# A change to a kernel

A Trainium2 kernel in raw Bass. Each change is traced through the code before it is run; then its result is given, and at the end why.

## The inputs

From the reference program:

~~~python
D_MODEL = 1024
BATCH = 1
SEQ = 256
DEPTH = 1
CHUNK = 64
N_HEADS_A = 16
HEAD_A = D_MODEL // N_HEADS_A
WIDTH_A = N_HEADS_A * HEAD_A
D_DECAY_LORA = 64
D_AAA_LORA = 64
D_GATE_LORA = 160
GN_EPS = 64e-5
SPLITS_A = (WIDTH_A, WIDTH_A, WIDTH_A, D_DECAY_LORA, D_AAA_LORA, D_GATE_LORA)
COLS_A = sum(SPLITS_A)
GMLP_CHUNK = 2 * CHUNK
N_GROUPS_B = 8
GROUP_B = 128
WIDTH_B = N_GROUPS_B * GROUP_B
LN_EPS = 1e-5
N_BRANCHES = 2
IN_COLS = COLS_A + 2 * WIDTH_B + N_BRANCHES * D_MODEL
N_EXPERTS = 32
TOP_K = 4
D_FF_EXPERT = D_MODEL
SWIGLU_LIMIT = 7.0
SWIGLU_ALPHA = 1.702
MOE_BLOCK = 128
RMS_EPS = 1e-5
kernel_name = "hybrid_rwkv7_gmlp_gated_moe_block"
_drawn_inputs = setup_inputs
def setup_inputs(seed: int = 0) -> dict:
    key = jax.random.key(seed)
    ks = jax.random.split(key, 32)
    L, D = DEPTH, D_MODEL
    f32 = jnp.float32
    def nrm(k, shape, scale):
        return jax.random.normal(k, shape, f32) * scale
    return {
        "x": jax.random.normal(ks[0], (BATCH, SEQ, D), f32),
        "norm1_g": 1.0 + nrm(ks[1], (L, D), 0.05),
        "w_in": nrm(ks[2], (L, D, IN_COLS), D ** -0.5),
        "b_gate": nrm(ks[3], (L, N_BRANCHES * D), 0.1),
        "time_mix": jax.random.uniform(ks[4], (L, COLS_A), f32),
        "w_decay_up": nrm(ks[5], (L, D_DECAY_LORA, WIDTH_A), D_DECAY_LORA ** -0.5),
        "w0": jax.random.uniform(ks[6], (L, WIDTH_A), f32, minval=-5.0, maxval=-1.0),
        "a_up": nrm(ks[7], (L, D_AAA_LORA, WIDTH_A), D_AAA_LORA ** -0.5),
        "a0": nrm(ks[8], (L, WIDTH_A), 0.1),
        "g_up": nrm(ks[9], (L, D_GATE_LORA, WIDTH_A), D_GATE_LORA ** -0.5),
        "k_k": 0.85 + nrm(ks[10], (L, WIDTH_A), 0.05),
        "k_a": 1.0 + nrm(ks[11], (L, WIDTH_A), 0.05),
        "r_k": nrm(ks[12], (L, WIDTH_A), 0.1),
        "gn_w": 1.0 + nrm(ks[13], (L, WIDTH_A), 0.05),
        "gn_b": nrm(ks[14], (L, WIDTH_A), 0.02),
        "ln_v_g": 1.0 + nrm(ks[15], (L, WIDTH_B), 0.05),
        "ln_v_b": nrm(ks[16], (L, WIDTH_B), 0.02),
        "w_spatial": nrm(ks[17], (L, N_GROUPS_B, GMLP_CHUNK, GMLP_CHUNK), GMLP_CHUNK ** -0.5),
        "b_spatial": 1.0 + nrm(ks[18], (L, N_GROUPS_B, GMLP_CHUNK), 0.1),
        "w_out": nrm(ks[19], (L, D, D), D ** -0.5),
        "norm2_g": 1.0 + nrm(ks[20], (L, D), 0.05),
        "w_router": nrm(ks[21], (L, D, N_EXPERTS), D ** -0.5),
        "b_router": nrm(ks[22], (L, N_EXPERTS), 0.01),
        "w_gate_up": nrm(ks[23], (L, N_EXPERTS, D, 2 * D_FF_EXPERT), D ** -0.5),
        "b_gate_up": nrm(ks[24], (L, N_EXPERTS, 2 * D_FF_EXPERT), 0.02),
        "w_down": nrm(ks[25], (L, N_EXPERTS, D_FF_EXPERT, D), D_FF_EXPERT ** -0.5),
        "b_down": nrm(ks[26], (L, N_EXPERTS, D), 0.02),
        "norm_f_g": 1.0 + nrm(ks[27], (D,), 0.05),
    }
def setup_inputs(seed=0):
    import zlib
    import numpy as np
    out = dict(_drawn_inputs(seed))
    spreads = {}
    factors = {'a0': 2.706, 'gn_b': 3.046, 'ln_v_b': 4.28, 'b_gate_up': 5.598, 'b_down': 6.461}
    for name, (base, spread) in spreads.items():
        noise = np.random.default_rng([zlib.crc32(name.encode()), seed]).standard_normal(out[name].shape)
        drawn = base * np.exp(spread * noise) if base else spread * noise
        out[name] = __import__('jax').numpy.asarray(drawn.astype(out[name].dtype))
    for name, factor in factors.items():
        out[name] = (out[name] * factor).astype(out[name].dtype)
    return out
~~~

## The kernel

This version passes the check below. Parts that the changes do not touch are left out, as marked.

~~~python
import numpy as np
import concourse.bass as bass
from concourse import mybir
from contextlib import ExitStack
T, D = 256, 1024
P = 128
KT = D // P
TB = T // P
HEADS, HD = 16, 64
CH = 64
NCH = T // CH
PAIRS = HEADS * NCH
SYS = KT * NCH
LORA = 64
GLORA = 160
COLS_A = 3 * D + 2 * LORA + GLORA
# ... lines 17 to 19 left out
SLOTS = 64
KAPPA = float(np.exp(-0.5))
# ... lines 22 to 24 left out
for _name, _n in (("norm1", KT), ("mix_r", KT), ("mix_k", KT), ("mix_v", KT), ("mix_lora", 3),
                  ("w0", KT), ("a0", KT), ("k_k", KT), ("k_a", KT), ("r_k", KT),
                  ("b_ga", KT), ("b_gb", KT), ("gn_w", KT), ("gn_b", KT)):
# ... lines 28 to 32 left out
for _name, _n in (("vectors", HEAD), ("ident", P), ("before", P), ("ones", P), ("iota_slot", 2 * SLOTS), ("iota_exp", EXPERTS),
                  ("gmask", P), ("headones", P), ("causal", P), ("carry", T), ("half_ident", CH), ("centre", CH)):
# ... lines 35 to 39 left out
for c in range(KT):
    A_COLS += [(c * P, P), (2 * D + c * P, P)]
U0, V0, G0 = COLS_A, COLS_A + D, COLS_A + 2 * D
F_LOADS = [c0 + 2 * P * i for c0 in (U0, G0 + D, G0) for i in range(4)]
W_IN, W_IN_SIZE = {}, 0
for _kind, _cols in (("a", A_COLS), ("v", [(V0 + 512 * n, 512) for n in range(2)]), ("f", [(c0, 2 * P) for c0 in F_LOADS])):
# ... lines 46 to 61 stand in the diff
    v[:, VROWS:VROWS + KT] = norm2_g[0].reshape(2, P, 4).transpose(1, 0, 2).reshape(P, KT)
    return v
def constants(vectors):
    c = np.zeros((P, CST_W), np.float32)
    p = np.arange(P)[:, None]
    j = np.arange(P)[None, :]
    def put(name, a):
        at, n = CST[name]
# ... lines 70 to 72 left out
    s, t = p % CH, j % CH
    put("gmask", np.where(j < CH, s < t, s <= t))
    put("headones", p // HD == j // HD)
    put("before", p < j)
    put("ones", 1.0)
    put("causal", p <= j)
    put("carry", (np.arange(T)[None, :] % CH) != 0)
    put("iota_slot", 1.0 + (np.arange(2 * SLOTS) % SLOTS)[None, :])
    put("iota_exp", np.arange(EXPERTS)[None, :])
    put("half_ident", p % HD == np.arange(HD)[None, :])
    put("centre", (p % HD == np.arange(HD)[None, :]) - 1.0 / HD)
    return c
def build(nc, cst, x, xt, w_in, w_decay_up, a_up, g_up, ln_v_g, ln_v_b, w_spatial, b_spatial, w_out, w_router, b_router,
# ... lines 86 to 91 left out
    with ctx:
        KB = 1024
        BASE = 16512
        TOP = 229344
        def at(name, off, cols, dt=fp32, parts=P):
# ... lines 97 to 121 left out
        GB = at("GB", SREG + 48 * KB, SYS * P)
        VC = at("VC", VREG, NCH * KT * HD)
# ... lines 124 to 128 left out
        FRONT = QREG + 2304
# ... lines 130 to 136 left out
        zv = [m1.take(f"zv{b}", T) for b in range(2)]
# ... lines 138 to 140 left out
        qb = [m1.take(f"q{b}", T) for b in range(2)]
# ... lines 142 to 161 left out
        zs = [at(f"zs{b}", FRONT + 45 * KB + 2 * KB * b, KT * HD) for b in range(2)]
        rb = at("rb", FRONT + 49 * KB, KT * HD)
        ub = at("ub", FRONT + 51 * KB, KT * HD)
# ... lines 165 to 176 left out
        TAIL_PARTS = {PIECES - 3: 2, PIECES - 2: 2, PIECES - 1: 4}
# ... lines 178 to 206 left out
        def C(name, rows=slice(0, P)):
            a, n = CST[name]
            return cs_[rows, a:a + n]
# ... lines 210 to 213 left out
        ps = ctx.enter_context(nc.psum_tensor("ps", [P, 8 * 512], fp32))
        def bank(b, lo=0, n=512, parts=slice(0, P)):
            return ps[parts, 512 * b + lo:512 * b + lo + n]
        def sem(name):
            return ctx.enter_context(nc.semaphore(name))
        wa_full = [sem(f"wa_full{i}") for i in range(8)]
        names = ("act_ready aff_in at_done at_out b0_ready b_in bk_out bonus_done bv_ready cst_in csum_ready dec_ready "
                 "dvec_ready e_out eps_ready f_done f_out feat_ready fin_ready first_half ga_done ga_ready gate_made gate_ready "
                 "gb_used gc_ready gl_done gn_log gram_done gram_out gt_ps gt_ready gu_in gu_read h_ready head_in kaff_ready "
                 "kp_ready kr_ready lanes_done lanes_ld lanes_st late_in lg_done ln_mean ln_root ln_var lo_act mT_ready mT_rest "
                 "m_ready mask_ready mixed neg_max nf_in npass_ready nrm_done nrm_log nrm_out o_out og_ready oh_ready oht_done "
                 "oht_out ones_set out_done pieces_read plast_out pos_done pos_moved proj_done pv_done q_ready r_done r_out "
# ... lines 226 to 233 stand in the diff
        class Own:
            def __init__(self, eng):
                self.eng, self.n = eng, {}
            def __call__(self, name):
                self.n[name] = self.n.get(name, 0) + 1
                self.eng.wait_ge(sm[name], self.n[name])
# ... lines 240 to 253 left out
        FILL = [["b6 s2 s3", "s4 s5 b7", "s6 s7"], ["a0 a1", "a2", "a3"], ["a4 a5", "a6", "a7"], ["", "", ""]]
        def filler(q, gap, kinds="abs"):
            return [(w[0], int(w[1])) for w in FILL[q][gap].split() if w[0] in kinds]
# ... lines 257 to 266 left out
        def hrows(hh):
            return slice(HD * hh, HD * hh + HD)
# ... lines 269 to 278 left out
        AR_v, GK_v = (of_chunk[:, :, w, :].rearrange("p q (c n) -> p c q n", c=KT) for w in range(2))
        BK_v = of_chunk[:, :, 2, :].rearrange("p q (c w j) -> p c w q j", c=KT, w=2)
        GB_v = GB[:, :].rearrange("p (c q n) -> p c q n", c=KT, q=NCH)
        VC_v = VC[:, :].rearrange("p (q c i) -> p q c i", q=NCH, c=KT)
# ... lines 283 to 287 left out
        by_q = lambda a: a.rearrange("p (q t) -> p q t", q=NCH)
# ... lines 289 to 324 left out
        def _(sp):
# ... lines 326 to 329 left out
            sp.dma_start(xacc[:, 0:D], x[0, 0:P, :]).then_inc(sm["x_in"], 16)
            for i in range(2):
                sp.dma_start(xT0[:, i * half:(i + 1) * half], xt[:, i * half:(i + 1) * half]).then_inc(sm["turned_in"], 16)
# ... lines 333 to 351 left out
            def out_weights(*ks):
                for k in ks:
                    sp.wait_ge(sm["f_done"], 2 * (8 + k // 2) + 2)
                    sp.dma_start(unit((k + 4) % 8), w_out[0, k * P:(k + 1) * P, :]).then_inc(unit_sem("o", k), 16)
# ... lines 356 to 371 left out
            sp.wait_ge(sm["y_done"], 2)
            load_part(0, 0)
            out_weights(2, 3, 4, 5)
            sp.wait_ge(sm["y_done"], 3)
# ... lines 376 to 379 left out
            sp.wait_ge(sm["y_done"], NCH)
# ... lines 381 to 383 left out
            sp.wait_ge(sm["m_ready"], KT * NCH)
            load_part(2, 1)
            sp.wait_ge(sm["wo_half"], 1)
# ... lines 387 to 407 left out
            sp.dma_start(out[0, 0:P, :], xacc[:, 0:D]).then_inc(sm["stored"], 16)
            sp.wait_ge(sm["fin_ready"], 4)
            sp.dma_start(out[0, P:T, HALF:D], xacc[:, D + HALF:2 * D]).then_inc(sm["stored"], 16)
            sp.wait_ge(sm["stored"], 32)
        @block.gpsimd
        def _(pool):
            pool.wait_ge(sm["h_ready"], 1)
            pool.dma_start(upw[0:LORA, :], w_decay_up[0]).then_inc(sm["upw_in"], 16)
            pool.dma_start(upw[LORA:P, :], a_up[0]).then_inc(sm["upw_in"], 16)
            pool.wait_ge(sm["up_done"], KT)
            pool.dma_start(bsp[:, :], b_spatial[0].rearrange("g i -> (g i)").partition_broadcast(P)).then_inc(sm["aff_in"], 16)
            pool.wait_ge(sm["feat_ready"], KT)
            pool.dma_start(wsr[:, :], w_spatial).then_inc(sm["ws_in"], 16)
            pool.dma_start(lng[:, :], ln_v_g[0].partition_broadcast(P)).then_inc(sm["aff_in"], 16)
            pool.dma_start(lnb[:, :], ln_v_b[0].partition_broadcast(P)).then_inc(sm["aff_in"], 16)
            pool.wait_ge(sm["x_st"], 16)
            pool.dma_start(gu1[:, :], g_up[0, 0:P, :]).then_inc(sm["gu_in"], 16)
            pool.dma_start(gu2[:, :], g_up[0, P:GLORA, :]).then_inc(sm["gu_in"], 16)
            pool.wait_ge(sm["sp_out"], GROUPS)
            pool.wait_ge(sm["x21_out"], 2)
# ... lines 428 to 436 left out
        def _(act):
            act_ = S.activation
            own = Own(act)
            act.dma_start(xacc[:, D:2 * D], x[0, P:T, :]).then_inc(sm["x_rest_in"], 16)
            act.dma_start(cs_[:, 0:HEAD + P], cst[:, 0:HEAD + P]).then_inc(sm["head_in"], 16)
            act.wait_ge(sm["eps_ready"], 1)
            act_(small[:, 63:64], small[:, 60:61], ACT.Sqrt).then_inc(sm["xrms"], 1)
            own("xrms")
            act.wait_ge(sm["x_in"], 16)
            act_(xj[0][:, :], xacc[:, 0:D], ACT.Square, accum_out=small[:, 0:1]).then_inc(sm["sumsq"], 1)
            own("sumsq")
            for tb in range(TB):
                if tb:
                    act.wait_ge(sm["sumsq_rest"], 1)
                act_(small[:, 2 + tb:3 + tb], small[:, tb:tb + 1], ACT.Sqrt, scale=1.0 / D, bias=small[:, 60:61]).then_inc(sm["x_root"], 1)
            def unshifted(n, dst, rows=P):
# ... lines 453 to 456 left out
                act_(dst[r, :], proj_slot(n)[r, :], ACT.Identity, scale=dvec[r, m_:m_ + 1]).then_inc(sm["z_copied"], 1)
            def lora_sigmoids(c):
                act.wait_ge(sm["up_done"], c + 1)
                cols = slice(c * T, (c + 1) * T)
                act_(sw[:, cols], bank(2 + 2 * (c % 2), 0, T), ACT.Sigmoid, bias=vcol("w0", c)).then_inc(sm["up_sig"], 1)
                act_(sa[:, cols], bank(3 + 2 * (c % 2), 0, T), ACT.Sigmoid, bias=vcol("a0", c)).then_inc(sm["up_sig"], 1)
# ... lines 463 to 471 left out
            for c in range(KT):
# ... lines 473 to 477 left out
                act_(sqb[c % 2][:, :], zk[:, c * T:(c + 1) * T], ACT.Square, scale=vcol("k_k", c)).then_inc(sm["sq_ready"], 1)
            def log_norms(c0, c1):
                act.wait_ge(sm["nrm_out"], c1)
                act_(nk[:, c0 * T:c1 * T], nk[:, c0 * T:c1 * T], ACT.Ln).then_inc(sm["nrm_log"], 1)
                own("nrm_log")
            def inverse_norm(c):
                act_(nk[:, c * T:(c + 1) * T], nk[:, c * T:(c + 1) * T], ACT.Exp, scale=-0.5).then_inc(sm["rn_ready"], 1)
            log_norms(0, KT - 2)
            inverse_norm(0)
            def turned_copies(c):
                act.wait_ge(sm["tr_done"], c + 1)
                act_(BK_v[:, c, 0, :, :], by_q(bank(6, 0, T)), ACT.Copy).then_inc(sm["bk_out"], 1)
                act.wait_ge(sm["vc_done"], c + 1)
                act_(BK_v[:, c, 1, :, :], by_q(bank(7, 0, T)), ACT.Copy).then_inc(sm["vc_out"], 1)
                act_(VC_v[:, :, c, :], by_q(bank(7, T, T)), ACT.Copy).then_inc(sm["vc_out"], 1)
            for c in range(KT):
                b = c % 2
                if c == 0:
                    act.wait_ge(sm["up_sig"], 2 * KT)
                if c >= 2:
                    act.wait_ge(sm["kp_ready"], c - 1)
                act_(kaff[b][:, :], sa[:, c * T:(c + 1) * T], ACT.Identity, scale=vcol("k_a", c), bias=dvec[:, MIXES + c:MIXES + c + 1]).then_inc(sm["kaff_ready"], 1)
                if c >= 2:
                    act.wait_ge(sm["feat_ready"], c - 1)
                unshifted(RV + 2 * c, zr[b])
                act.wait_ge(sm["csum_ready"], c + 1)
                if c == 0:
                    act.wait_ge(sm["ones_set"], 2)
                act_(dec_at(b, 1), by_q(csum[:, :]), ACT.Exp, scale=-KAPPA).then_inc(sm["dec_ready"], 1)
                act_(inv[b][:, :], csum[:, :], ACT.Exp, scale=KAPPA).then_inc(sm["dec_ready"], 1)
                if c >= 2:
                    act.wait_ge(sm["vc_done"], c - 1)
                    act.wait_ge(sm["bv_ready"], c - 1)
                unshifted(RV + 2 * c + 1, zv[b])
                act.wait_ge(sm["dec_ready"], 2 * c + 1)
                act_(plast[:, c * NCH:(c + 1) * NCH], dec[b][:, CH:NCH * (CH + 1):CH + 1], ACT.Copy).then_inc(sm["plast_out"], 1)
                if c + 1 < KT:
                    inverse_norm(c + 1)
                if c == 1:
                    log_norms(KT - 2, KT)
                if c:
                    turned_copies(c - 1)
            def value_gelu(m_):
                n, tb = m_ // 2, m_ % 2
                act.wait_ge(sm["pv_done"], m_ + 1)
                act_(vsb[:, tb * D + 512 * n:tb * D + 512 * n + 512], bank(m_), ACT.Gelu, accum_out=small[:, 320 + 2 * n + tb:321 + 2 * n + tb]).then_inc(sm["v_out"], 1)
# ... lines 524 to 526 left out
            def gate_sigmoid(t):
# ... lines 528 to 531 left out
                act_((sgb if kind == "b" else sga)[c % 2][:, :], f_slot(t), ACT.Sigmoid, bias=vcol("b_gb" if kind == "b" else "b_ga", c)).then_inc(sm["f_out"], 1)
# ... lines 533 to 536 left out
            for hh in range(2):
                for k in range(2):
                    lo, l0 = HD * hh + 32 * k, 64 * hh + 32 * k
# ... lines 540 to 546 left out
            act.wait_ge(sm["wst_ready"], 1)
# ... lines 548 to 556 left out
            act.dma_start(scr_x.rearrange("l s t -> l (s t)"), xl[:, :]).then_inc(sm["x_st"], 16)
            u_gelu(4)
            act.wait_ge(sm["x_st"], 16)
            for hh in range(2):
                for k in range(2):
                    lo, l0 = HD * hh + 32 * k, 64 * hh + 32 * k
                    act.dma_start(GBs[lo:lo + 32, :, 32 * k:32 * k + 32], scr_x[l0:l0 + 32].rearrange("l s t -> s l t")).then_inc(sm["xt_in"], 16)
# ... lines 564 to 568 left out
            act.wait_ge(sm["w1_done"], 1)
            act_(xw[32:64, :], ps[32:64, 4 * 512:6 * 512], ACT.Copy).then_inc(sm["w1_out"], 1)
            gate_sigmoid(tile_no("b", 4))
            act.wait_ge(sm["x21_done"], 1)
            act_(GBs[0:32, :, 32:64], ps[0:32, 6 * 512:8 * 512].rearrange("p (s n) -> p s n", s=SYS), ACT.Copy).then_inc(sm["x21_out"], 1)
            gate_sigmoid(tile_no("b", 5))
            for q in range(NCH):
                act.wait_ge(sm["r_done"], q + 1)
                act_(rb[:, :], bank(4), ACT.Copy).then_inc(sm["r_out"], 1)
# ... lines 578 to 583 left out
                act.wait_ge(sm["y_done"], q + 1)
                act_(ysq[:, :], bank(7), ACT.Square).then_inc(sm["ysq_out"], 1)
                if q < NCH - 1:
                    act_(yn[q][:, :], bank(7), ACT.Copy).then_inc(sm["y_out"], 1)
                for kind, c in filler(q, 2, "ab"):
                    gate_sigmoid(tile_no(kind, c))
                act.wait_ge(sm["var_done"], q + 1)
                if q:
                    act.wait_ge(sm["yn_ready"], q)
                act_(rd[:, :], bank(3), ACT.Ln, scale=1.0 / HD, bias=small[:, 62:63]).then_inc(sm["gn_log"], 1)
                own("gn_log")
                act_(rd[:, :], rd[:, :], ACT.Exp, scale=-0.5).then_inc(sm["rd_ready"], 1)
            def x2_square(tb, half):
                act.wait_ge(sm["o_out"], 2 * tb + half + 1)
                act_(aT[:, :], x2p[:, tb * D + HALF * half:tb * D + HALF * (half + 1)], ACT.Square,
                     accum_out=small[:, 20 + 2 * tb + half:21 + 2 * tb + half]).then_inc(sm["sumsq"], 1)
                own("sumsq")
            def x2_root(tb):
                act.wait_ge(sm["ss_ready"], tb + 1)
                act_(small[:, 28 + tb:29 + tb], small[:, 21 + 2 * tb:22 + 2 * tb], ACT.Sqrt, scale=1.0 / D, bias=small[:, 26 + tb:27 + tb]).then_inc(sm["xrms"], 1)
# ... lines 604 to 613 left out
            act.wait_ge(sm["x2_ps"], 2)
            act_(mT_v[:, :, 0:P], ps[:, 4 * 512:6 * 512].rearrange("p (k t) -> p k t", k=KT), ACT.Copy).then_inc(sm["mT_ready"], 1)
            own("mT_ready")
            x2_square(1, 0)
            act.wait_ge(sm["x2_ps"], 3)
            act_(mT_v[:, 0:4, P:T], bank(4).rearrange("p (k t) -> p k t", k=4), ACT.Copy).then_inc(sm["mT_ready"], 1)
# ... lines 620 to 624 left out
            def last_slots_out(p):
                act.wait_ge(sm["pieces_read"], quarters_read(p, PIECES - 1))
                b, slots = dn_place(LAST)
                act_(slots[:, :], bank(b), ACT.Copy).then_inc(sm["ysl_out"], 1)
            def slots_out(p, e):
                act.wait_ge(sm["pieces_read"], quarters_read(p, dn_piece(e)))
                act_(ysl[:, :], bank(DN_BANK), ACT.Copy).then_inc(sm["ysl_out"], 1)
            def moe(p, read_count=None):
                if read_count is None:
                    last_slots_out(p - 1)
                for e in range(EXPERTS + 1):
                    if 2 <= e < EXPERTS:
                        slots_out(p, e - 2)
                    if e >= 1:
                        act.wait_ge(sm["oht_done"], after(p, e))
                        act_(oht[(e - 1) % 2][:, :], bank(MISC_BANK, 0, T), ACT.Copy).then_inc(sm["oht_out"], 1)
                        act.wait_ge(sm["at_done"], after(p, e))
                        b, turned = at_place(e - 1)
                        act_(turned[:, :], bank(b), ACT.Copy).then_inc(sm["at_out"], 1)
                    if e == EXPERTS:
                        slots_out(p, e - 2)
                    if e == WHOLE and read_count is not None:
                        act.wait_ge(sm["gt_ps"], TB)
                        act_(gt[64:96, :], bank(MISC_BANK, 0, T, slice(64, 96)), ACT.Copy).then_inc(sm["gt_ready"], 1)
# ... lines 649 to 654 left out
            act_(small[:, 63:64], small[:, 60:61], ACT.Sqrt).then_inc(sm["xrms"], 1)
# ... lines 656 to 658 left out
            for tb in range(TB):
                act.wait_ge(sm["sc_done"], done * TB + tb)
                act_(x2p[:, 0:D], ps[:, 2 * tb * 512:(2 * tb + 2) * 512], ACT.Square, accum_out=small[:, 20 + tb:21 + tb]).then_inc(sm["sumsq"], 1)
                own("sumsq")
                act_(small[:, 22 + tb:23 + tb], small[:, 20 + tb:21 + tb], ACT.Sqrt, scale=1.0 / D, bias=small[:, 60:61]).then_inc(sm["xrms"], 1)
                own("xrms")
            act.wait_ge(sm["fin_ready"], 3)
            act.dma_start(out[0, P:T, 0:HALF], xacc[:, D:D + HALF]).then_inc(sm["third_stored"], 16)
            act.wait_ge(sm["third_stored"], 16)
        @block.vector
        def _(dve):
# ... lines 670 to 674 left out
            for b in range(2):
                V.memset(dec[b][:, 0:NCH * (CH + 1):CH + 1], 1.0).then_inc(sm["ones_set"], 1)
            dve.wait_ge(sm["x_rest_in"], 16)
            V.scalar_tensor_tensor(xj[1][:, :], xacc[:, D:2 * D], 1.0, xacc[:, D:2 * D], MUL, MUL, accum_out=small[:, 1:2]).then_inc(sm["sumsq_rest"], 1)
            for tb in range(TB):
                dve.wait_ge(sm["x_root"], tb + 1)
                V.reciprocal(small[:, 4 + tb:5 + tb], small[:, 2 + tb:3 + tb]).then_inc(sm["rs_ready"], 1)
            dve.wait_ge(sm["head_in"], 16)
            dve.wait_ge(sm["turned_in"], 32)
            dve.wait_ge(sm["rs_ps"], TB)
            for k in range(KT):
                c_ = slice(k * T, (k + 1) * T)
                V.scalar_tensor_tensor(hT[:, c_], xT0[:, c_], vcol("norm1", k), bank(4, 0, T), MUL, MUL).then_inc(sm["h_ready"], 1)
# ... lines 688 to 691 left out
            def mix(n, dst, col, rows=P):
                dve.wait_ge(sm["z_copied"], n + 1)
# ... lines 694 to 704 left out
            def gram_evac(c):
                dve.wait_ge(sm["gram_done"], c + 1)
                for b_, dst in ((4, GB_v), (5, GK_v)):
                    V.tensor_tensor(dst[:, c, :, :], bank(b_).rearrange("p (q t) -> p q t", q=NCH),
                                    C("gmask").unsqueeze(1).to_broadcast([P, NCH, P]), MUL).then_inc(sm["gram_out"], 1)
            def bonus_values(c):
                dve.wait_ge(sm["bonus_done"], c + 1)
                V.tensor_tensor(XM_v[:, c, :], bank(3, 0, T), zv[c % 2][:, :], MUL).then_inc(sm["bv_ready"], 1)
            for c in range(KT):
# ... lines 714 to 722 left out
                V.tensor_tensor_scan(csum[:, :], C("carry"), sw[:, cols], 0.0, MUL, ADD).then_inc(sm["csum_ready"], 1)
# ... lines 724 to 728 left out
                V.scalar_tensor_tensor(kr[:, :], zk[:, cols], vcol("k_k", c), nk[:, cols], MUL, MUL).then_inc(sm["kr_ready"], 1)
                dve.wait_ge(sm["kp_ready"], c + 1)
                dve.wait_ge(sm["mixed"], RV + 2 * c + 1)
                if c >= 2:
                    dve.wait_ge(sm["bonus_done"], c - 1)
                V.scalar_tensor_tensor(qb[b][:, :], zr[b][:, :], vcol("r_k", c), kp[:, :], MUL, MUL).then_inc(sm["q_ready"], 1)
# ... lines 735 to 737 left out
                if c >= 2:
                    dve.wait_ge(sm["tr_done"], c - 1)
# ... lines 740 to 755 left out
            dve.wait_ge(sm["ws_in"], 16)
            V.tensor_tensor(by_g(wst), by_g(wsr), C("causal").unsqueeze(1).to_broadcast([P, GROUPS, P]), MUL).then_inc(sm["wst_ready"], 1)
            dve.wait_ge(sm["lanes_ld"], 16)
            for s in range(31):
# ... lines 760 to 768 left out
                if s == 12:
                    dve.wait_ge(sm["v_out"], 4)
                    link(V.tensor_tensor(small[:, 324:326], small[:, 320:322], small[:, 322:324], ADD))
                    V.tensor_scalar(small[:, 324:326], small[:, 324:326], -1.0 / D, None, MUL).then_inc(sm["ln_mean"], 2)
            def normed_values(tb):
# ... lines 774 to 776 left out
                V.tensor_tensor(v_, v_, lnb[:, :], ADD).then_inc(sm["vn_ready"], 1)
# ... lines 778 to 794 left out
                link(V.scalar_tensor_tensor(XM_v[:, c, :], XM_v[:, c, :], vcol("gn_b", c), GA_v[:, c, :], ADD, MUL))
# ... lines 796 to 798 left out
                V.tensor_scalar(GA_v[:, c, :], GA_v[:, c, :], vcol("gn_w", c), None, MUL).then_inc(sm["ga_ready"], 1)
# ... lines 800 to 807 left out
            dve.wait_ge(sm["xt_in"], 64)
            for lo in (0, HD):
                V.transpose(xw[lo:lo + 32, :].rearrange("s (q t) -> s q t", q=SYS), GBs[lo:lo + 32, :, 0:32]).then_inc(sm["x1_ready"], 1)
# ... lines 811 to 813 left out
            dve.wait_ge(sm["w1_done"], 1)
            V.tensor_copy(xw[96:128, :], ps[96:128, 4 * 512:6 * 512]).then_inc(sm["w1_out"], 1)
            gate_work("b", 2)
            gate_work("b", 3)
            dve.wait_ge(sm["x21_done"], 1)
            V.tensor_copy(GBs[64:96, :, 32:64], ps[64:96, 6 * 512:8 * 512].rearrange("p (s n) -> p s n", s=SYS)).then_inc(sm["x21_out"], 1)
# ... lines 820 to 834 left out
            def normalised(q):
                dve.wait_ge(sm["rd_ready"], q + 1)
                dve.wait_ge(sm["y_out"], q + 1)
                V.tensor_tensor(yn[q][:, :], yn[q][:, :], rd[:, :], MUL).then_inc(sm["yn_ready"], 1)
            def token_cols(q):
                return slice(q * CH, (q + 1) * CH)
            def merged(q, cs):
                dve.wait_ge(sm["yn_ready"], q + 1)
# ... lines 843 to 846 left out
            for q in range(NCH):
# ... lines 848 to 851 left out
                dve.wait_ge(sm["u_done"], q + 1)
                V.tensor_copy(ub[:, :], bank(5)).then_inc(sm["u_out"], 1)
# ... lines 854 to 868 left out
            dve.wait_ge(sm["y_done"], NCH)
            dve.wait_ge(sm["ysq_out"], NCH)
            link(V.tensor_tensor(by_c(t1[:, :]), by_c(bank(7)), GA_v[:, :, token_cols(last)], MUL))
            merged(2, slice(0, KT))
            dve.wait_ge(sm["rd_ready"], NCH)
# ... lines 874 to 881 left out
            def half_mean(tb):
                dve.wait_ge(sm["sumsq"], 2 * tb + 2)
                V.tensor_scalar(small[:, 26 + tb:27 + tb], small[:, 20 + 2 * tb:21 + 2 * tb], 1.0 / D, RMS_EPS, MUL, ADD).then_inc(sm["ss_ready"], 1)
            def inverse_rms(tb):
                dve.wait_ge(sm["xrms"], 2 + tb)
# ... lines 887 to 912 left out
            def slots_of(pair, tb):
                for i in range(2):
                    e = 2 * pair + i
                    col = tb * EXPERTS + e
                    c0 = tb * 2 * SLOTS + i * SLOTS
# ... lines 918 to 933 left out
            V.tensor_tensor(wr[:, :].rearrange("p (k n) -> p k n", k=KT), wr[:, :].rearrange("p (k n) -> p k n", k=KT),
                            vec[:, VROWS:VROWS + KT].unsqueeze(2).to_broadcast([P, KT, EXPERTS]), MUL).then_inc(sm["wr_ready"], 1)
# ... lines 936 to 939 left out
            dve.wait_ge(sm["x2_ps"], 4)
# ... lines 941 to 947 left out
            def gathered(p, pair, half, b):
                dve.wait_ge(sm["ga_done"], p * EXPERTS + 2 * pair + half + 1)
                r = VROWS + 4 * half
                V.tensor_tensor(by_k(xT[pair % 2])[:, 4 * half:4 * half + 4, :], by_k(bank(b)),
                                vec[:, r:r + 4].unsqueeze(2).to_broadcast([P, 4, 2 * SLOTS]), MUL).then_inc(sm["xt_out"], 1)
# ... lines 953 to 958 left out
            def moe(p, read_count=None):
# ... lines 960 to 972 left out
                for e in range(EXPERTS):
# ... lines 974 to 994 left out
                    V.scalar_tensor_tensor(uc[:, :], uc[:, :], 1.0, gc[:, :], ADD, MUL).then_inc(sm["ug_ready"], 1)
                    dve.wait_ge(sm["ug_ready"], after(p, e + 1))
# ... lines 997 to 1003 left out
            for tb in range(TB):
                dve.wait_ge(sm["xrms"], 5 + tb)
# ... lines 1006 to 1010 left out
        def _(pe):
# ... lines 1012 to 1018 left out
            def project(n):
# ... lines 1020 to 1027 left out
                elif n == RV + 2:
                    pe.wait_ge(sm["up_sig"], 2 * KT)
# ... lines 1030 to 1036 left out
            def lora_up(c):
                if c == 0:
                    pe.wait_ge(sm["lo_act"], 1)
                    pe.wait_ge(sm["upw_in"], 32)
                if c >= 2:
                    pe.wait_ge(sm["up_sig"], 2 * (c - 1))
                for b_, rows in ((2, slice(0, LORA)), (3, slice(LORA, P))):
                    last = mm(bank(b_ + 2 * (c % 2), 0, T), upw[rows, c * P:(c + 1) * P], zl[0][rows, :], start=True, stop=True)
                last.then_inc(sm["up_done"], 1)
            def key_norms(c):
# ... lines 1047 to 1051 left out
                mm(bank(6, 0, T), C("headones"), sqb[c % 2][:, :], start=True, stop=True).then_inc(sm["nrm_done"], 1)
            def products(c):
                b = c % 2
                part = lambda w, q, hh: bf[b][hrows(hh), w * T + q * CH:w * T + (q + 1) * CH]
# ... lines 1056 to 1058 left out
                for q in range(NCH):
                    for w in range(2):
                        for hh in range(2):
                            last = mm(bank(4 + w, q * P, P, hrows(hh if w == 0 else 1 - hh)), part(w, q, hh), AR_v[hrows(hh), c, q, :], start=True, stop=True)
                last.then_inc(sm["gram_done"], 1)
                if c:
                    pe.wait_ge(sm["bk_out"], c)
                    pe.wait_ge(sm["vc_out"], 2 * c)
                pe.wait_ge(sm["mixed"], RV + 2 * c + 2)
                for q in range(NCH):
                    for hh in range(2):
                        last = mm(bank(6, q * HD, HD, hrows(hh)), part(0, q, hh), C("half_ident", hrows(hh)), start=True, stop=True)
                        if q == NCH - 1 and hh == 1:
                            last.then_inc(sm["tr_done"], 1)
# ... lines 1073 to 1084 stand in the diff
            lora_up(1)
            for c in range(1, KT):
                project(KEYS + c)
                key_norms(c - 1)
                if c + 1 < KT:
                    lora_up(c + 1)
# ... lines 1091 to 1097 left out
            def value_chunk(m_):
# ... lines 1099 to 1102 left out
                elif m_ == 3:
# ... lines 1104 to 1108 left out
            def tile(t):
# ... lines 1110 to 1114 left out
                else:
                    pe.wait_ge(sm["v_out"], t + 1)
                wv = unit((2 * j + 4) % 8, 2).rearrange("p (k n) -> p k n", k=KT)
                for k in range(KT):
                    last = mm(f_slot(t), wv[:, k, P * (t % 2):P * (t % 2) + P], hv[:, k, :], start=k == 0, stop=k == KT - 1, skip_group_check=True)
                last.then_inc(sm["f_done"], 1)
            def with_x11():
                pe.wait_ge(sm["x1_ready"], 2)
                pe.wait_ge(sm["wst_ready"], 1)
                for s in range(SYS):
                    for lo in (0, HD):
                        last = mm(ps[lo + 32:lo + 64, 4 * 512 + 32 * s:4 * 512 + 32 * (s + 1)], GBs[lo:lo + 32, s, 32:64], xw[lo:lo + 32, 32 * s:32 * (s + 1)], start=True, stop=True)
                last.then_inc(sm["w1_done"], 1)
            def with_x22():
                pe.wait_ge(sm["w1_out"], 2)
                pe.wait_ge(sm["vc_out"], 2 * KT)
# ... lines 1131 to 1133 left out
                last.then_inc(sm["x21_done"], 1)
            def spatial(g):
                pe.wait_ge(sm["vn_ready"], 2)
# ... lines 1137 to 1167 left out
            of_head = lambda c: slice(c * HD, (c + 1) * HD)
            def at_once(*groups):
                for c in range(KT):
                    for one in groups:
                        for hh in range(2):
                            one(c, hh)
            def rows_of_values(q):
                if q:
                    pe.wait_ge(sm["r_out"], q)
                else:
                    pe.wait_ge(sm["w1_out"], 2)
                def one(c, hh):
                    m = mm(bank(4, c * HD, HD, hrows(hh)), GK_v[hrows(1 - hh), c, q, 0:CH], VC_v[hrows(1 - hh), q, c, :], start=c == 0, stop=q == 0, skip_group_check=True)
                    if (c, hh) == (KT - 1, 1):
                        m.then_inc(sm["rk_done" if q else "r_done"], 1)
                return one
            def rows_of_state(q):
                pe.wait_ge(sm["s_out"], q)
                pe.wait_ge(sm["rk_done"], q)
                def one(c, hh):
                    m = mm(bank(4, c * HD, HD, hrows(hh)), AR_v[hrows(hh), c, q, 0:CH], zs[q % 2][hrows(hh), of_head(c)], start=False, stop=True, skip_group_check=True)
# ... lines 1189 to 1191 left out
            def solved(q):
                pe.wait_ge(sm["r_out"], q + 1)
                if q:
                    pe.wait_ge(sm["u_out"], q)
                else:
                    pe.wait_ge(sm["x21_out"], 2)
                def one(c, hh):
                    m = mm(bank(5, c * HD, HD, hrows(hh)), GB_v[hrows(hh), c, q, 0:CH], rb[hrows(hh), of_head(c)], start=True, stop=True)
                    if (c, hh) == (KT - 1, 1):
                        m.then_inc(sm["u_done"], 1)
                return one
            def state_of_values(q):
                if q:
                    pe.wait_ge(sm["s_out"], q)
                else:
                    pe.wait_ge(sm["x21_out"], 2)
                def one(c, hh):
                    m = mm(bank(6, c * HD, HD, hrows(hh)), BK_v[hrows(1 - hh), c, 1, q, :], VC_v[hrows(1 - hh), q, c, :], start=c == 0, stop=False, skip_group_check=True)
                    if (c, hh) == (KT - 1, 1):
                        m.then_inc(sm["sk_done"], 1)
                return one
            def state_of_solved(q):
                pe.wait_ge(sm["u_out"], q + 1)
                pe.wait_ge(sm["sk_done"], q + 1)
                def one(c, hh):
                    m = mm(bank(6, c * HD, HD, hrows(hh)), BK_v[hrows(hh), c, 0, q, :], ub[hrows(hh), of_head(c)], start=False, stop=True, skip_group_check=True)
                    if (c, hh) == (KT - 1, 1):
                        m.then_inc(sm["s_done"], 1)
# ... lines 1220 to 1244 stand in the diff
            def variances(q):
                pe.wait_ge(sm["ysq_out"], q + 1)
                if q:
                    pe.wait_ge(sm["gn_log"], q)
                else:
                    pe.wait_ge(sm["sp_out"], GROUPS)
                mm(bank(3), C("headones"), ysq[:, :], start=True, stop=True).then_inc(sm["var_done"], 1)
# ... lines 1252 to 1261 left out
            def project_out(tb, half_, ks):
                for k in ks:
                    if tb == 0 and half_ == 0:
# ... lines 1265 to 1267 left out
                        elif k == 4:
                            pe.wait_ge(sm["m_ready"], 2 * KT)
                        pe.wait_ge(unit_sem("o", k), unit_filled("o", k))
                    elif tb:
                        pe.wait_ge(sm["m_ready"], KT * NCH)
                    last = mm(bank(2 * tb + half_), XM_v[:, k, tb * P:(tb + 1) * P], unit((k + 4) % 8)[:, 512 * half_:512 * half_ + 512], start=k == 0, stop=k == KT - 1, skip_group_check=True)
                if KT - 1 in ks:
                    last.then_inc(sm["out_done"], 1)
                elif tb and half_:
                    last.then_inc(sm["wo_half"], 1)
            last_chunk = NCH - 1
# ... lines 1279 to 1285 stand in the diff
                    at_once(rows_of_state(q))
                if q:
                    variances(q - 1)
                if q < last_chunk:
# ... lines 1290 to 1306 stand in the diff
            project_out(0, 1, range(KT))
            mv = mT[:, :].rearrange("p (k t) -> p k t", k=KT)
            def turn_x2(tb, half):
                pe.wait_ge(sm["o_out"], 2 * tb + half + 1)
                if tb:
                    pe.wait_ge(sm["mT_ready"], 1)
                for k in range(4 * half, 4 * half + 4):
                    last = tr(ps[:, 4 * 512 + k * P:4 * 512 + (k + 1) * P], x2p[:, tb * D + k * P:tb * D + (k + 1) * P], ident)
                last.then_inc(sm["x2_ps"], 1)
            def logits(tb):
                pe.wait_ge(sm["mT_ready"], tb + 1)
                pe.wait_ge(sm["wr_ready"], 1)
# ... lines 1319 to 1324 left out
            def residual(tb):
                pe.wait_ge(sm["o_out"], 2 * tb + 2)
                for half in range(2):
                    mm(bank(OUT_BANK + 2 * tb + half), ident, x2p[:, tb * D + HALF * half:tb * D + HALF * (half + 1)].rearrange("q (j p) -> q p j", j=4), start=False, stop=False, skip_group_check=True)
# ... lines 1329 to 1339 left out
            def down_bias():
                pe.wait_ge(sm["gt_ready"], 1)
                for tb in range(TB):
                    for half in range(2):
                        mm(bank(OUT_BANK + 2 * tb + half), gt[64:96, tb * P:(tb + 1) * P], bd[:, HALF * half:HALF * (half + 1)], start=False, stop=False, skip_group_check=True)
# ... lines 1345 to 1348 left out
            mm(bank(6, 96, EXPERTS), C("ones"), m0, start=True, stop=False, skip_group_check=True).then_inc(sm["pos_done"], 1)
            turn_x2(1, 1)
            logits(1)
            def last_positions():
                pe.wait_ge(sm["mask_ready"], 2)
                mm(bank(6, 96, EXPERTS), C("before"), m1_, start=False, stop=True, skip_group_check=True).then_inc(sm["pos_done"], 1)
# ... lines 1355 to 1379 left out
            def down(p, e, quarters=range(4)):
# ... lines 1381 to 1384 left out
                for quarter in quarters:
                    part, first = divmod(quarter * TAIL_PARTS.get(n, 1), 4)
                    if quarter == 0:
                        pe.wait_ge(ring_full[slot_of(n)], 16 * fill_of(p, n))
                    elif part and not first:
                        pe.wait_ge(part_full[n, part], 16 * (p + 1))
                    for r in (2 * quarter, 2 * quarter + 1):
                        c0 = r % 4 * P + r // 4 * SLOTS
# ... lines 1393 to 1403 left out
            def turn_acts(p, e):
                pe.wait_ge(sm["act_ready"], after(p, e + 1))
                if 0 < e < LAST:
                    pe.wait_ge(sm["ysl_out"], after(p, e))
# ... lines 1408 to 1411 left out
            def scatter(p, e, tbs=range(TB)):
                pe.wait_ge(sm["ysl_out"], after(p, e + 1))
# ... lines 1414 to 1422 left out
            def moe(p, read_count=None):
                first_pass = read_count is not None
                xt_of = lambda pair, half: p * EXPERTS + 2 * pair + half + 1
                if not first_pass:
                    pe.wait_ge(sm["ysl_out"], after(p, 0))
# ... lines 1428 to 1434 left out
                for e in range(EXPERTS):
# ... lines 1436 to 1438 left out
                    for k in range(KT):
                        if e % 2 == 0 and k % 4 == 0:
                            pe.wait_ge(sm["xt_out"], xt_of(e // 2, k // 4))
# ... lines 1442 to 1449 left out
                        if k == 2:
# ... lines 1451 to 1453 left out
                            if e:
                                if e % 2 == 0:
                                    pe.wait_ge(sm["xt_out"], xt_of(e // 2, 1))
                                elif gathering:
                                    pe.wait_ge(sm["xt_out"], xt_of(pair, 0))
# ... lines 1459 to 1466 left out
                        if first_pass and e == 2 and k == 0:
                            pe.wait_ge(sm["xt_out"], xt_of(1, 1))
                            mm(bank(MISC_BANK, 0, EXPERTS), C("ones"), m0, start=True, stop=False)
                            mm(bank(MISC_BANK, 0, EXPERTS), C("ones"), m1_, start=False, stop=True).then_inc(sm["pos_done"], 1)
# ... lines 1471 to 1492 left out
def kernel(**inputs):
    import numpy as _np
    import concourse.bacc as _bacc
    from concourse.bass_utils import run_bass_kernel_spmd as _run
    nc = _bacc.Bacc("TRN2", target_bir_lowering=False, num_devices=1)
    columns = ("norm1_g", "b_gate", "time_mix", "w0", "a0", "k_k", "k_a", "r_k", "gn_w", "gn_b", "norm2_g")
    inputs = {name: _np.asarray(a) for name, a in inputs.items()}
# ... lines 1500 to 1505 stand in the diff
    for name, a in arrays.items():
        args[name] = nc.dram_tensor(name, a.shape, mybir.dt.from_np(a.dtype), kind="ExternalInput").ap()
    out = nc.dram_tensor("out", (1, T, D), mybir.dt.float32, kind="ExternalOutput").ap()
    build(nc, out=out, **args)
    r = _run(nc, [arrays], core_ids=[0])
    return r.results[0]["out"]
~~~

## The check

Each version is built for the chip and then run in the instruction-level simulator with its race detector on. The run must end, and the outputs must be finite and agree with the reference within bounds. A version can fail by a data race, a semaphore race, a deadlock, NaN or inf, wrong values, a read of memory that it has not written, or a refusal by the build. The simulator fills memory that was never written with NaN and refuses most reads of bytes that still belong to an earlier tile. The race detector takes semaphore waits and drains, with what follows from them, as order. Queue order serves between TensorE's matmuls and transposes, except in the row-tile case below; on another engine it does not order a compute instruction's write after an earlier compute instruction's read, whatever the distance. It also counts as data races, when nothing orders them, two engines on one PSUM bank and 32-partition quadrant, reads included; two matmuls from different row tiles of one tiling mode into one bank and quadrant; and two Pool instructions in which different Q7 cores both read or both write the same 16 partitions, the cores being counted from each operand's start partition. A wait on an engine's compute instruction covers its earlier compute instructions. Most reads of SBUF or PSUM bytes last written under another tensor's name are refused, padding included.

## Change 1, to the kernel above

~~~diff
--- before.py
+++ after.py
@@ -46,16 +46,23 @@
     for _n, (_c0, _w) in enumerate(_cols):
         W_IN[_kind, _n] = (W_IN_SIZE, _c0, _w)
         W_IN_SIZE += D * _w
+def swapped(a, axis=-1):
+    a = np.moveaxis(np.asarray(a), axis, -1)
+    a = a.reshape(*a.shape[:-1], KT, 2, HD)[..., ::-1, :].reshape(a.shape)
+    return np.moveaxis(a, -1, axis)
 def projection_blocks(w):
     flat = np.empty(W_IN_SIZE, np.float32)
+    w = w.copy()
+    for c0 in (2 * D, U0, V0, G0, G0 + D):
+        w[:, c0:c0 + D] = swapped(w[:, c0:c0 + D])
     for at, c0, n in W_IN.values():
         flat[at:at + D * n].reshape(P, KT, n)[...] = w[:, c0:c0 + n].reshape(KT, P, n).transpose(1, 0, 2)
     return flat
 def feature_columns(norm1_g, b_gate, time_mix, w0, a0, k_k, k_a, r_k, gn_w, gn_b, norm2_g):
     mix = time_mix[0]
-    of = dict(norm1=norm1_g[0], mix_r=mix[0:D], mix_k=mix[D:2 * D], mix_v=mix[2 * D:3 * D], mix_lora=mix[3 * D:],
-              w0=w0[0], a0=a0[0], k_k=k_k[0], k_a=k_a[0], r_k=r_k[0], b_ga=b_gate[0, 0:D], b_gb=b_gate[0, D:2 * D],
-              gn_w=gn_w[0], gn_b=gn_b[0])
+    of = dict(norm1=norm1_g[0], mix_r=mix[0:D], mix_k=mix[D:2 * D], mix_v=swapped(mix[2 * D:3 * D]), mix_lora=mix[3 * D:],
+              w0=w0[0], a0=a0[0], k_k=k_k[0], k_a=k_a[0], r_k=r_k[0], b_ga=swapped(b_gate[0, 0:D]), b_gb=swapped(b_gate[0, D:2 * D]),
+              gn_w=swapped(gn_w[0]), gn_b=swapped(gn_b[0]))
     v = np.zeros((P, HEAD), np.float32)
     for name, (r, n) in VEC.items():
         v[:, r:r + n] = np.pad(of[name], (0, n * P - of[name].size)).reshape(n, P).T
@@ -226,8 +233,8 @@
                  "rd_ready rk_done rn_ready rs_ps rs_ready s_done s_out sc_done sig_done sk_done sp_done sp_out sq_ready "
                  "ss_ready stored sumsq sumsq_rest third_stored tr_done turned_in u_done u_out ug_ready up_done up_sig upw_in "
                  "v_out var_done vc_done vc_out vn_ready w1_done w1_out wo_half wr_ready ws_in wst_ready x1_ready x21_done "
-                 "x21_out x2_ps x_in x_rest_in x_root x_st xrms xt_in xt_out y_done y_out yk_done yn_ready ysl_out ysq_out "
-                 "z_copied ").split()
+                 "x21_out x2_ps x_in x_rest_in x_root x_st xrms xt_in xt_out y_done y_out yk_done yn_ready ys_done ysl_out "
+                 "ysq_out z_copied ").split()
         sm = {n: sem(n) for n in names}
         ring_full = [sem(f"ring_full{i}") for i in range(RING)]
         part_full = {(n, i): sem(f"part_full{i}_of_{n}") for n, parts in TAIL_PARTS.items() for i in range(1, parts)}
@@ -1073,12 +1080,14 @@
                         mm(bank(7, q * HD, HD, hrows(hh)), part(1, q, 1 - hh), C("half_ident", hrows(1 - hh)), start=True, stop=True)
                 for q in range(NCH):
                     for hh in range(2):
-                        last = mm(bank(7, T + q * HD, HD, hrows(1 - hh)), zv[b][hrows(hh), q * CH:(q + 1) * CH], C("centre", hrows(hh)), start=True, stop=True)
+                        last = mm(bank(7, T + q * HD, HD, hrows(hh)), zv[b][hrows(hh), q * CH:(q + 1) * CH], C("centre", hrows(hh)), start=True, stop=True)
                 last.then_inc(sm["vc_done"], 1)
                 pe.wait_ge(sm["q_ready"], c + 1)
                 if c:
                     pe.wait_ge(sm["bv_ready"], c)
-                mm(bank(3, 0, T), C("headones"), qb[b][:, :], start=True, stop=True).then_inc(sm["bonus_done"], 1)
+                for hh in range(2):
+                    last = mm(bank(3, 0, T, hrows(1 - hh)), C("ones", hrows(hh))[:, 0:HD], qb[b][hrows(hh), :], start=True, stop=True)
+                last.then_inc(sm["bonus_done"], 1)
             for n in range(4):
                 project(n)
             lora_up(0)
@@ -1220,25 +1229,27 @@
                 return one
             def outputs_of_values(q):
                 if q:
-                    pe.wait_ge(sm["y_out"], q)
-                    pe.wait_ge(sm["ysq_out"], q)
+                    pe.wait_ge(sm["ys_done"], q)
                 else:
                     pe.wait_ge(sm["x21_out"], 2)
                 def one(c, hh):
-                    m = mm(bank(7, c * CH, CH, hrows(hh)), VC_v[hrows(1 - hh), q, c, :], GK_v[hrows(1 - hh), c, q, CH:P], start=c == 0, stop=False, skip_group_check=True)
+                    m = mm(bank(7, c * CH, CH, hrows(1 - hh)), VC_v[hrows(1 - hh), q, c, :], GK_v[hrows(1 - hh), c, q, CH:P], start=q == 0 and c == 0, stop=False, skip_group_check=True)
                     if (c, hh) == (KT - 1, 1):
                         m.then_inc(sm["yk_done"], 1)
                 return one
             def outputs_of_state(q):
-                pe.wait_ge(sm["yk_done"], q + 1)
+                pe.wait_ge(sm["y_out"], q)
+                pe.wait_ge(sm["ysq_out"], q)
                 def one(c, hh):
-                    mm(bank(7, c * CH, CH, hrows(hh)), zs[q % 2][hrows(hh), of_head(c)], AR_v[hrows(hh), c, q, CH:P], start=False, stop=False, skip_group_check=True)
+                    m = mm(bank(7, c * CH, CH, hrows(1 - hh)), zs[q % 2][hrows(hh), of_head(c)], AR_v[hrows(hh), c, q, CH:P], start=c == 0, stop=False, skip_group_check=True)
+                    if (c, hh) == (KT - 1, 1):
+                        m.then_inc(sm["ys_done"], 1)
                 return one
             def outputs_of_solved(q):
                 pe.wait_ge(sm["u_out"], q + 1)
                 pe.wait_ge(sm["yk_done"], q + 1)
                 def one(c, hh):
-                    m = mm(bank(7, c * CH, CH, hrows(hh)), ub[hrows(hh), of_head(c)], GB_v[hrows(hh), c, q, CH:P], start=False, stop=True, skip_group_check=True)
+                    m = mm(bank(7, c * CH, CH, hrows(1 - hh)), ub[hrows(hh), of_head(c)], GB_v[hrows(hh), c, q, CH:P], start=False, stop=True, skip_group_check=True)
                     if (c, hh) == (KT - 1, 1):
                         m.then_inc(sm["y_done"], 1)
                 return one
@@ -1279,7 +1290,7 @@
             at_once(rows_of_values(0))
             for q in range(NCH):
                 if q == 0:
-                    at_once(state_of_values(q))
+                    at_once(state_of_values(q), outputs_of_values(q))
                 elif q < last_chunk:
                     at_once(rows_of_state(q), state_of_values(q))
                 else:
@@ -1290,17 +1301,19 @@
                     fill(q, 0)
                 else:
                     project_out(0, 0, range(0, 4))
-                at_once(solved(q), outputs_of_values(q))
                 if q == 0:
-                    at_once(rows_of_values(q + 1))
-                elif q < last_chunk:
-                    at_once(outputs_of_state(q), rows_of_values(q + 1))
+                    at_once(solved(q), rows_of_values(q + 1))
                 else:
-                    at_once(outputs_of_state(q))
+                    at_once(solved(q), outputs_of_state(q))
+                    if q < last_chunk:
+                        at_once(outputs_of_values(q), rows_of_values(q + 1))
+                    else:
+                        at_once(outputs_of_values(q))
                 fill(q, 1)
                 if q < last_chunk:
-                    at_once(state_of_solved(q))
-                at_once(outputs_of_solved(q))
+                    at_once(state_of_solved(q), outputs_of_solved(q))
+                else:
+                    at_once(outputs_of_solved(q))
                 fill(q, 2)
             project_out(0, 0, range(4, KT))
             variances(last_chunk)
@@ -1500,6 +1513,8 @@
     arrays, args = {name: a for name, a in inputs.items() if name not in columns}, {}
     arrays["cst"] = constants(feature_columns(**{name: inputs[name] for name in columns}))
     arrays["xt"] = inputs["x"][0].reshape(T, KT, P).transpose(2, 1, 0).reshape(P, KT * T)
+    arrays["g_up"], arrays["w_out"] = swapped(inputs["g_up"]), swapped(inputs["w_out"], 1)
+    arrays["ln_v_g"], arrays["ln_v_b"] = swapped(inputs["ln_v_g"]), swapped(inputs["ln_v_b"])
     arrays["w_in"] = projection_blocks(inputs["w_in"][0])
     arrays["w_spatial"] = inputs["w_spatial"][0].transpose(2, 0, 1).reshape(P, GROUPS * P)
     arrays = {name: _np.ascontiguousarray(a) for name, a in arrays.items()}
~~~

### Trace

1. The diff, hunk by hunk.
- Host: `swapped` exchanges the two 64-wide halves of each 128 block. It is applied to `w_in` columns at `2*D, U0, V0, G0, G0+D` and to `mix_v`, `b_ga`, `b_gb`, `gn_w`, `gn_b`.
- Semaphore `ys_done` is added.
- `products`: the centre matmul output in bank 7 moves to `hrows(hh)`. The bonus becomes two matmuls into bank 3, inputs `hrows(hh)`, output `hrows(1 - hh)`.
- `outputs_of_*`: bank 7 outputs move to `hrows(1 - hh)`; start flags and waits change.
- Chunk loop: `at_once` groups are paired anew (banks 4 to 7).
- Host: `g_up`, `w_out` (axis 1), `ln_v_g`, `ln_v_b` are swapped.

2. Host layout. `swapped(w[:, c0:c0+D])` reshapes to (1024, 8, 2, 64), reverses the 2, and the reshape back copies, so the assignment does not alias. `w_out` axis 1 is the contraction row, which matches the swapped features of `XM_v`. Are u, v and the spatial groups consistent? `GROUP_B = 128`, so the swap stays inside a group; `w_spatial` and `b_spatial` go by group and token. Layer-norm statistics over 1024 features are unchanged by a permutation. The merged tensor is swapped in every term; the lines of `merged` and `gate_work` are partly left out.

3. `VC_v` placement. Before, `zv[hrows(hh)]` held head hh and landed on `hrows(1 - hh)`, so head h sat on rows 1-h. Now `zv[hrows(hh)]` holds head 1-hh and lands on `hrows(hh)`: head h on rows 1-h again. `rows_of_values` and `state_of_values` read what they read before. Tile positions are now (row 0, col 0) and (row 64, col 64). Do they meet the neighbouring matmul? The preceding `mm(bank(7, q*HD, HD, hrows(hh)), part(1, q, 1-hh), ...)` writes bank 7 rows 0-63 from row tile 64 and rows 64-127 from row tile 0.

4. That neighbour, run by hand for c = 0. The first loop issues, per q: bank 6 (row 0 to out 0), bank 7 (row 64 to out 0-63), bank 6 (row 64 to out 64), bank 7 (row 0 to out 64-127). The last one, q = 3, hh = 1, writes bank 7 columns 192-255, partitions 64-127, from row tile 0. Its partner, hh = 0, writes partitions 0-63 from row tile 64.
The second loop follows with no `wait_ge` between the loops in the printed lines. In the passing version: hh = 0 reads `zv[hrows(0)]` (row tile 0) and writes `hrows(1)`, partitions 64-127; hh = 1 reads row tile 64 and writes partitions 0-63. So in bank 7 partitions 0-63 were always written from row tile 64 and 64-127 from row tile 0, in both loops.
After the change: q = 0, hh = 0 writes bank 7 columns 256-319, partitions 0-63, from row tile 0. The first loop wrote bank 7 partitions 0-63 from row tile 64. All are K = 64, M = 64 matmuls, one tiling mode. Different columns do not help: the Trainium skill, "PSUM — Partial Sum Buffer", states that different row tiles may not reach one bank at once, that software must synchronise them, and that two such writes to one bank and quadrant raise the collision error.

5. Is there any order between them? The only increment in the first loop is `last.then_inc(sm["tr_done"], 1)` on the bank 6 matmul at q = 3, hh = 1. PE does not wait on `tr_done` between the loops; the hunk shows the bank 7 line directly followed by `for q in range(NCH):`. The waits `bk_out`, `vc_out`, `mixed` stand before the first loop and cannot cover its matmuls. Queue order does not serve across row tiles of one tiling mode in one bank and quadrant. The pair (first loop, hh = 0, row tile 64, bank 7 quadrants 0-1) and (second loop, hh = 0, row tile 0, same bank and quadrants) is unordered, and likewise hh = 1 on quadrants 2-3. This is a data race at c = 0, on every schedule.

6. Bonus matmuls. hh = 0: stationary `C("ones", 0:64)[:, 0:64]`, moving `qb[0:64]`, out bank 3 partitions 64-127, row tile 0; hh = 1: row tile 64 to partitions 0-63. Disjoint quadrants. Across c the mapping is constant and `bv_ready` c orders the DVE read. For c = 0, `lora_up` wrote bank 3 from row tile 64 with M = 128, another tiling mode, and `up_sig` at `2 * KT` is waited in `project`. Head h's sum lands on rows 1-h, where `zv` now holds head h. `ones` is 1.0 everywhere, loaded with the other constants. This closes.

7. Bank 7 in the chunk loop. Row tile to output: values row 1-hh to out 1-hh; state row hh to out 1-hh; solved row hh to out 1-hh.
- q = 0: values waits `x21_out` 2 (DVE and ACT reads of banks 6-7), start at c = 0 for both hh, each clearing its own quadrants. Solved waits `yk_done` 1: ordered.
- q = 1: state waits `y_out` 1, `ysq_out` 1, starts the group; values waits `ys_done` 1, incremented on state's last matmul; solved waits `yk_done` 2.
- q = 3: `y_out` 3 is reached (copies for q < 3), `ys_done` 3, `yk_done` 4.
Each row-tile change is behind a semaphore. `with_x22` writes banks 6-7 earlier and is covered through `x21_out`.

8. Waits hoisted by `at_once` arguments. `at_once(outputs_of_values(q), rows_of_values(q+1))` waits `ys_done` q, issued earlier, and `r_out` q+1, already waited by `solved`. `at_once(state_of_solved, outputs_of_solved)` waits `u_out`, `sk_done`, `yk_done`, all from earlier groups. `outputs_of_state(q)` reads `zs[q % 2]` after `s_out` q, waited in `rows_of_state`. `y_out` q comes from ACT after `y_done` q, issued in the previous trip. `rows_of_values(1)` at q = 0 overwrites bank 4 after `r_out` 1. No cycle appears; the ACT lines 578 to 583 are left out.

9. Values after bank 7. `ysq`, `headones` variance and `rd` follow the swapped rows; `GA_v` uses swapped `gn_w` and gate, consistent with y on rows 1-h.

10. Weighing. The layout, flags and chunk-loop order hold. The fault of steps 4 and 5 is certain and met first, in `products(0)`: the centre matmuls now write bank 7 from the opposite row tile to the key-transpose matmuls just before, with no wait. The forecast is a data race.

Verdict before the run: it fails with a data race (chance of passing: 6 in 100).

### Result

The version failed with a data race.

~~~text
PsumBankConflict: PSUM bank conflict (core 0): PE WRITE(ps) and the earlier PE WRITE(ps) both use PSUM bank 7, partitions 0-31, and nothing orders them: the earlier instruction is PE instruction #176 and engine PE is only synchronized with PE instructions through #130. PSUM collision: two Tensor Engine matmuls from different row tiles (stationary operands at SBUF partitions 64 and 0, tiling mode 64x64) write the same PSUM bank quadrant (partitions 0-63 and 0-63) without ordering. The PE array runs different row tiles of one tiling mode concurrently; on trn2 this is NRT error 1004 (PSUM_COLLISION) at 4 or more fp32 columns per matmul and silently wrong sums at 1-2 columns.
Prior Instruction I-4846 :  PE Matmult out=[dt.float32@ps_set+3776:[[4096, 64], [1, 64]]] in=[dt.float32@consts_49_set+92952:[[1432, 64], [1, 64]], dt.float32@bf0_81_set+33216:[[512, 64], [1, 64]]] start_tensor_calc=True stop_tensor_calc=True tile_size=(64, 64) tile_position=(64, 0) 
Current Instruction I-4849 :  PE Matmult out=[dt.float32@ps_set+3840:[[4096, 64], [1, 64]]] in=[dt.float32@consts_49_set+1368:[[1432, 64], [1, 64]], dt.float32@zv0_70_set:[[256, 64], [1, 64]]] start_tensor_calc=True stop_tensor_calc=True tile_size=(64, 64) tile_position=(0, 0) 
  F
~~~

## Trying a fix

Steps 4 and 5 found it. Column 3776 is bank 7 plus 192, key transpose q = 3, hh = 0, row tile 64; 3840 is centre q = 0, hh = 0, row tile 0. A repair can supply a completion wait between loops, keeping the new layout.

~~~diff
--- before.py
+++ after.py
@@ -1076,7 +1076,8 @@
                     for hh in range(2):
                         last = mm(bank(6, q * HD, HD, hrows(hh)), part(0, q, hh), C("half_ident", hrows(hh)), start=True, stop=True)
+                        last = mm(bank(7, q * HD, HD, hrows(hh)), part(1, q, 1 - hh), C("half_ident", hrows(1 - hh)), start=True, stop=True)
                         if q == NCH - 1 and hh == 1:
                             last.then_inc(sm["tr_done"], 1)
-                        mm(bank(7, q * HD, HD, hrows(hh)), part(1, q, 1 - hh), C("half_ident", hrows(1 - hh)), start=True, stop=True)
+                pe.wait_ge(sm["tr_done"], c + 1)
                 for q in range(NCH):
                     for hh in range(2):
~~~

`tr_done` now rises once per c on the last key transpose, and PE waits for it before the centre matmuls, so both hh pairs are ordered. ACT and DVE keep their counts and only see a later event; PE waits for its own issued work, so no cycle arises. The next c is covered by `vc_out`. The risk is a fault hidden in the rearranged chunk loop or in left-out lines of the swapped layout; the printed parts agree, so passing is likely. Chance of passing: 85 in 100.

The patched version passed the check.

The run confirms that the wait on `tr_done` at `c + 1`, raised by the last bank 7 key transpose, orders the reported pair and that nothing else in change 1 fails the check; the patched version was not run on a chip. It cures the fault. The wait also holds the centre matmuls behind the bank 6 transposes, with which they do not race, and ACT's bank 6 copy waits for one matmul more. A wait between the loops was not the only repair. In bank 6 the centre outputs would meet transposes of their own row tile, but ACT's bank 6 copy, which waits only on `tr_done`, would then have to wait for the centre matmuls as well, and the copy into `VC_v` would have to read bank 6.

## Why change 1 failed

The rule stands in the message and in the Trainium skill, "PSUM — Partial Sum Buffer": writes from different row tiles of one tiling mode to one bank and quadrant collide unless software orders them. Both give error 1004 from 4 fp32 columns, and these matmuls write 64, so a chip is exposed too (not run). Before the change, the centre output at `hrows(1 - hh)` kept each half of bank 7 on one row tile through both loops, so queue order was enough.

The trace in hindsight. Steps 4 and 5 decided it and hold: they named the reported pair. Step 6 rested on left-out lines twice: that the `up_sig` wait under `n == RV + 2` precedes `products(0)`, and that `ones` is loaded in time. Step 7 inferred the banks of `with_x22` from their readers; steps 2, 8 and 9 leaned on unprinted merge, gate and ACT lines. The patched version keeps the host swaps, the bonus matmuls and the chunk loop as change 1 left them and passes, which settles those doubts for the simulator only. The trace named no second fault, and none showed.

To carry over. When a change alters the output partitions of a tiled matmul, list row tile against output quadrant for every matmul that writes the same PSUM bank and that no PE wait yet covers; a wait on an instruction issued before such a matmul does not cover it. A quadrant of one bank written from two row tiles of one tiling mode needs a wait or an explicit drain between the two writes, or another bank or quadrant for one of them, or one row tile for both, even at disjoint columns.
